# A change to a kernel

A Trainium2 kernel in raw Bass. Each change is traced through the code before it is run; then its result is given, and at the end why.

## The inputs

From the reference program:

~~~python
D_MODEL = 1024
BATCH = 1
SEQ = 256
DEPTH = 2
HEAD_DIM = 64
MEM_DIM = D_MODEL // 4
MEM_HEADS = MEM_DIM // HEAD_DIM
MEM_LEN = 256
FOX_DIM = D_MODEL - MEM_DIM
FOX_HEADS = FOX_DIM // HEAD_DIM
CONV_DIM = D_MODEL - MEM_DIM
CONV_WIDTH = 31
Q_BLOCK = 128
D_FF = ((8 * D_MODEL // 3 + 127) // 128) * 128
N_EXPERTS = 8
TOP_K = 2
EXPERT_FF = 7 * D_MODEL // 2
EXPERT_BLOCK = 128
N_FOX = (DEPTH + 1) // 2
N_CONV = DEPTH // 2
EPS = 1e-6
NEG_INF = -1e30
DEPTH_2 = 1
CHUNK = 64
N_DIFF_HEADS = 4
N_SB_HEADS = 8
DIFF_WIDTH = N_DIFF_HEADS * 2 * HEAD_DIM
SB_WIDTH = N_SB_HEADS * HEAD_DIM
MIX_WIDTH = DIFF_WIDTH + SB_WIDTH
IN_WIDTH = 3 * MIX_WIDTH
D_FF_2 = 4 * D_MODEL
ROPE_THETA = 10000.0
NORM_EPS = 1e-6
N_MOD = 6
_drawn_inputs = setup_inputs
def setup_inputs(seed=0):
    out = dict(first_inputs(seed))
    for name, value in second_inputs(seed + 1).items():
        if name != "x":
            out[name + "_2"] = value
    return out
def setup_inputs(seed=0):
    import zlib
    import numpy as np
    out = dict(_drawn_inputs(seed))
    spreads = {}
    factors = {'norm_mix': 3.631,
     'norm_mem': 8.0,
     'g_mq': 8.0,
     'g_mk': 8.0,
     'fox_g_q': 8.0,
     'fox_g_k': 7.895,
     'conv_b_in': 3.987,
     'conv_dw_b': 3.052,
     'conv_ln_g': 4.541,
     'conv_ln_b': 5.178,
     'ada_b_2': 3.416,
     'mix_norm_g_2': 8.0,
     'lambda_q1_2': 8.0,
     'lambda_k1_2': 8.0,
     'lambda_k2_2': 8.0,
     'diff_subln_g_2': 158.892,
     'ffn_norm_g_2': 18.603,
     'final_norm_g_2': 23.795}
    for name, (base, spread) in spreads.items():
        noise = np.random.default_rng([zlib.crc32(name.encode()), seed]).standard_normal(out[name].shape)
        drawn = base * np.exp(spread * noise) if base else spread * noise
        out[name] = __import__('jax').numpy.asarray(drawn.astype(out[name].dtype))
    for name, factor in factors.items():
        out[name] = (out[name] * factor).astype(out[name].dtype)
    return out
~~~

## The kernel

This version passes the check below. Parts that the changes do not touch are left out, as marked.

~~~python
from contextlib import ExitStack
import numpy as np
import concourse.bass as bass
from concourse import mybir
F32 = mybir.dt.float32
F32R = mybir.dt.float32r
I32 = mybir.dt.int32
U32 = mybir.dt.uint32
ALU = mybir.AluOpType
ACT = mybir.ActivationFunctionType
AX_X = mybir.AxisListType.X
P = 128
D = 1024
KT = D // P
T = 256
TT = T // P
# ... lines 17 to 62 left out
C_ID, C_HEAD, C_ONES = 0, P, 2 * P
C_EPS = 3 * P
C_ROT = C_EPS + 1
# ... lines 66 to 165 left out
class Sessions:
    def __init__(self):
        self.fills, self.drains, self.at = [0] * 8, [0] * 8, {}
    def add(self, name, bank, own_signal=False, own_drain=False):
        assert name not in self.at, name
        self.at[name] = (bank, self.fills[bank] + 1, self.drains[bank])
        if not own_drain:
            self.drains[bank] += 1
        if not own_signal:
            self.fills[bank] += 1
def build(nc, x_dram, mem_dram, c_dram, cst_dram, cols_dram, main_dram, moe_dram, out):
    ctx = ExitStack()
    with ctx:
# ... lines 179 to 181 left out
        def sem(name):
            if name not in sems:
                sems[name] = ctx.enter_context(nc.semaphore(name))
            return sems[name]
# ... lines 186 to 192 left out
        hT = sb("hT", [P, KT, T])
# ... lines 194 to 218 left out
        kept = sb("kept", [P, 2, TT])
# ... lines 220 to 235 left out
        def cc(at, n=P):
            return cst[:, at:at + n]
        ident, headones, ones, rot = cc(C_ID), cc(C_HEAD), cc(C_ONES), cc(C_ROT)
# ... lines 239 to 241 left out
        def view(at, a, b, base=None):
# ... lines 243 to 259 left out
        y_tok = big[:, 2048:3072]
# ... lines 261 to 263 left out
        y_kept = y_got[0]
        sq4 = big[:, 5888:7936]
        sel = view(5120, TT, CAP)
        scat = big[:, 5376:5376 + T]
# ... lines 268 to 299 left out
        S = Sessions()
        def product(name, b):
            S.add(name, b, own_signal=True)
        S.add("idle_start", 5, own_signal=True, own_drain=True)
        S.add("nsum0", 6)
        product("mk0", 7)
        S.add("idle_mem0", 3, own_signal=True, own_drain=True)
# ... lines 307 to 336 left out
        MEM_SPLITS = {4: "ci4", 5: "ci2", 6: "ci5"}
        DVE_MEM_SPLITS = {5: "ci4", 7: "ci2"}
        def add_attention(rng):
            n, a0 = len(rng), rng[0]
            for i in range(n + PV_LAG):
                if i < n:
                    S.add(f"sc{a0 + i}", (a0 + i) % 2)
                if 0 <= i - T_LAG < n:
                    S.add(f"pT{a0 + i - T_LAG}", 2 + (a0 + i) % 2)
                if 0 <= i - PV_LAG < n and (i - PV_LAG) % 2 == 0:
                    g = (a0 + i - PV_LAG) // 2
                    S.add(f"pv{g}", 4 + g % 2, own_signal=True)
        for a in fox_maps:
            S.add(f"sc{a}", 5)
            S.add(f"pT{a}", 6)
            if a % 2 == 0:
                S.add(f"pv{a // 2}", (7, 4)[a // 2 % 2], own_signal=True)
        for j in range(4):
            product(f"fo{j}", j)
        S.add("nsum2", 6)
        S.add("nrms2", 6, own_drain=True)
        S.add("idle_ffn0", 7, own_signal=True, own_drain=True)
        for c in range(FF0_CH):
            product(f"g{c}", 2 * c % 3)
            product(f"u{c}", (2 * c + 1) % 3)
        for j in range(4):
            product(f"down0_{j}", 4 + j)
        product("mk1", 1)
        S.add("nsum3", 4)
        product("mv1", 2)
        S.add("qsum8", 0)
        S.add("qrms8", 0)
        product("mq1", 3)
        for j, name in enumerate(CI_ORDER):
            product(name, 5 + j % 3)
            if j == 0:
                S.add("qsum9", 4)
                S.add("qrms9", 4)
        for j, c in enumerate(PE_CHUNKS):
            product(f"conv{c}", 6 + j % 2)
        add_attention(mem_maps)
        S.add("lnsum", 4)
        S.add("lnvar", 5)
        for j in range(4):
            product(f"co{j}", j)
        S.add("nsum4", 4)
        S.add("router", 5)
        S.add("lgT", 6)
        for j in range(4):
            S.add(f"ztok{j}", j)
        S.add("mcum", 5)
# ... lines 388 to 398 stand in the diff
        ROT_AT = {14: 0, 17: 1, 19: 2, 21: 3}
        SBH = 8
        DIFF_PAIRS = len(diff_maps) // 2
        SB_PAIRS = SBH // 2
        def pair(g):
            return (2 * g, 2 * g + 1) if 0 <= g < SB_PAIRS else ()
        for h in range(2 * len(WIN)):
            if h % 2 == 0:
                product(WIN[h // 2], 6 + h // 2 % 2)
            if h % 4 == 0:
                for i in pair(h // 4 - 2):
                    S.add(f"sbx{i}", 2 + i % 2)
                for i in pair(h // 4 - 1):
                    S.add(f"sbs{i}", i % 2)
            if h % 4 == 3 and h >= 11:
                S.add(f"sbo{h // 4 - 2}", 4, own_signal=True)
            if h in ROT_AT:
                S.add(f"rot{ROT_AT[h]}", 5)
        add_attention(diff_maps)
        product("wo0", 6)
        product("wo1", 7)
        for q in range(DIFF_PAIRS):
            S.add(f"sub{q}", 0)
            S.add(f"subr{q}", (1, 5)[q % 2])
        product("wo2", 2)
        product("wo3", 3)
        S.add("nsum6", 4)
        S.add("nrms6", 4, own_drain=True)
        S.add("idle_ffn2", 7, own_signal=True, own_drain=True)
        for c in range(FF2_CH):
            product(f"a{c}", c % 4)
        for j in range(4):
            product(f"down2_{j}", 4 + j)
        S.add("nsum7", 0)
        S.add("nrms7", 0, own_drain=True)
        ring = ((qT[:, 4:6, :], vv[:, :, 2 * T:3 * T]), (att_pT[:, 0, :], att_pT[:, 1, :]))
        def qk_squares(k):
            sq = ring[k < 2 or k >= 8][k % 2]
            return sq.rearrange("p (a b) -> p a b", a=2) if k < 2 or k >= 8 else sq
        def fox_out(g):
            at = slice(T * g, T * g + T)
            return (flat(ah)[:, at], flat(al)[:, at]) if g < 4 else [t[:, maps[2 * g]["to"], :] for t in (xh, xl)]
        def fox_pv(g):
            return bank(f"pv{g}")[:, 0:T]
        def bank(name):
            return ps[:, S.at[name][0], :]
        def claim(pe, name):
            b, _, k = S.at[name]
            if k:
                pe.wait_ge(sem(f"drained{b}"), k)
        def wait_filled(eng, name):
            b, k, _ = S.at[name]
            eng.wait_ge(sem(f"filled{b}"), k)
        def wait_drained(eng, name):
            b, _, k = S.at[name]
            eng.wait_ge(sem(f"drained{b}"), k + 1)
        def filled(name):
            return sem(f"filled{S.at[name][0]}")
# ... lines 457 to 464 stand in the diff
                eng.wait_ge(sem("sq_added"), added[-1] + 1)
            else:
                eng.wait_ge(sem("norm_sq"), 4 * k + j + 1)
        def past_moe(count, nb):
            return count if nb is None else nb * MOE_UNITS + count
        def wait_done(eng, name, nb=None):
            eng.wait_ge(sem("unit_done"), past_moe(POS[name] + 1, nb))
        def wait_loaded(eng, n, nb=None):
            turns = 16 * (n // RAW + 1)
            eng.wait_ge(sem(f"ring_loaded{n % RAW}"), turns if nb is None else nb * (16 * MOE_UNITS // RAW) + turns)
        RAW_STREAM = {name: r for r, name in enumerate(
            ("mem0", "x", "ffn0", "mem1", "mix1", "ffn1", "mix2", "ffn2", "final"))}
        SPLIT_STREAM = {name: s for s, name in enumerate(("mem0", "x", "ffn0", "mem1", "mix1", "mix2", "ffn2"))}
        def wait_raw(eng, name, k=KT - 1):
            eng.wait_ge(sem("norm_raw"), KT * RAW_STREAM[name] + k + 1)
        def wait_hi(eng, name, k=KT - 1):
            eng.wait_ge(sem("norm_hi"), KT * SPLIT_STREAM[name] + k + 1)
        POOL_TILES = {"mem0": 0, "x": 0, "ffn0": 0, "mem1": KT, "mix1": 0, "mix2": 0, "ffn2": 0}
        def wait_lo(eng, name, k=None):
            before = list(POOL_TILES)[:SPLIT_STREAM[name]]
            by_pool, mine = sum(POOL_TILES[b] for b in before), POOL_TILES[name]
            if mine and (k is None or k < mine):
                eng.wait_ge(sem("norm_lo_pool"), by_pool + (mine if k is None else k + 1))
            if mine < KT and (k is None or k >= mine):
                eng.wait_ge(sem("norm_lo_dve"), KT * len(before) - by_pool + (KT if k is None else k + 1) - mine)
        block = ctx.enter_context(nc.Block())
        @block.sync
        def _(sp):
            def load(n, nb=None):
                if n >= RAW:
                    before = UNITS[n - RAW]
                    if before not in POS:
                        sp.wait_ge(sem("ada_done"), int(before[3:]) + 1)
                    elif n >= U0 + RAW or n < U0:
                        sp.wait_ge(sem("lo_ready"), past_moe(POS[before] + 1, nb))
                    else:
                        sp.wait_ge(sem("lo_ready"), past_moe(POS0 + n - U0 - RAW + 1, nb))
                src = main_dram[n:n + 1, :, :].rearrange("a p f -> p (a f)")
                sp.dma_start(raw[:, n % RAW, :], src).then_inc(sem(f"ring_loaded{n % RAW}"), 16)
            def load_expert(j, e):
                s = (U0 + j) % RAW
                src = moe_dram[e, j:j + 1, :, :].rearrange("a b p f -> p (a b f)")
                sp.dma_start(raw[:, s, :], src).then_inc(sem(f"ring_loaded{s}"), 16)
            load(0)
            sp.dma_start(flat(mem0), mem_dram).then_inc(sem("ld_mem"), 16)
            sp.dma_start(cst[:, 0:C_ROT], cst_dram[:, 0:C_ROT]).then_inc(sem("ld_cst"), 16)
            sp.dma_start(cols[:, :], cols_dram).then_inc(sem("ld_cols"), 16)
            sp.dma_start(flat(hT), x_dram).then_inc(sem("ld_x"), 16)
            def zero_rows():
                sp.wait_ge(sem("keys_zeroed"), 1)
# ... lines 515 to 534 left out
            with sp.Fori(0, last) as i:
                e = sp.value_load(etab[0:1, bass.ds(i + 1, 1)], min_val=0, max_val=E - 1)
                for j in range(MOE_UNITS):
                    sp.wait_ge(sem("lo_ready"), i * MOE_UNITS + POS0 + MOE_UNITS + j - RAW + 1)
                    load_expert(j, bass.ds(e, 1))
                    if j == 12:
                        sp.wait_ge(sem("moe_y"), i * 2 + 3)
                        sp.dma_start(y_rows[bass.ds(i, 1), :, :].rearrange("a p f -> p (a f)"),
                                     y_tok).then_inc(sem("y_stored"), 16)
# ... lines 544 to 555 left out
        def _(pool):
# ... lines 557 to 616 left out
            pool.memset(y_tok[:, 0:1], 0.0).then_inc(sem("moe_y"), 1)
# ... lines 618 to 641 left out
            pool.tensor_tensor(marks[:, 2:4], kept[:, 0, :], kept[:, 1, :], ALU.add).then_inc(sem("y_all"), 1)
# ... lines 643 to 648 left out
            for t in range(TT):
# ... lines 650 to 655 left out
                pool.tensor_tensor(y_kept[:, t, :], y_got[0][:, t, :], y_got[1][:, t, :],
                                   ALU.add).then_inc(sem("y_kept"), 1)
            for j in range(4):
                wait_drained(pool, f"scat{j}")
# ... lines 660 to 676 left out
        def _(act):
# ... lines 678 to 892 left out
            def diagonals(first, last):
                for n in range(first, last):
# ... lines 895 to 898 left out
                    act.activation(diag[:, n % DIAG_RING, :], ident, ACT.Copy,
# ... lines 900 to 1008 left out
            def block_out(past):
                act.wait_ge(sem("y_stored"), past(16) + 1)
                for g in range(2):
                    act.activation(y_tok[:, 512 * g:512 * g + 512], ps[:, 4 + g, :],
                                   ACT.Copy).then_inc(sem("moe_y"), 1)
# ... lines 1014 to 1024 left out
            for j in range(4):
                wait_drained(act, f"scat{j}")
# ... lines 1027 to 1135 left out
        def _(pe):
# ... lines 1137 to 1146 left out
            def turn(name, pieces):
                claim(pe, name)
                for at, src in pieces:
                    ins = pe.transpose(bank(name)[:, at:at + P], src, ident)
                ins.then_inc(filled(name), 1)
            def norm_sum(k, src=sqz):
                claim(pe, f"nsum{k}")
# ... lines 1154 to 1157 left out
                ins.then_inc(filled(f"nsum{k}"), 1)
            def add_by_token(k, c, src, first=0, last=KT - 1):
                for t in range(TT):
                    at = T * c + P * t
                    ins = mm(bank(f"nsum{k}")[:, t:t + 1], src[:, at:at + P], ones[:, 0:1], start=(c == first and t == 0),
                             stop=(c == last), skip_group_check=True)
                return ins
            def norm_sum_by_token(k, idle):
                claim(pe, f"nsum{k}")
                pairs = SUM_PAIRS[k]
# ... lines 1168 to 1171 left out
                ins.then_inc(filled(f"nsum{k}"), 1)
# ... lines 1173 to 1175 left out
                claim(pe, f"nrms{k}")
                for t in range(TT):
                    ins = pe.transpose(bank(f"nrms{k}")[:, P * t:P * t + P], rcol[:, t:t + 1].broadcast_to([P, P]), ident)
                ins.then_inc(filled(f"nrms{k}"), 1)
                if idle:
                    keep_running(idle, 12)
            def head_sum(k):
                pe.wait_ge(sem("qk_sq"), k + 1)
                claim(pe, f"qsum{k}")
                for a in range(2):
                    for t in range(TT):
                        at = 4 * a + 2 * t
                        ins = mm(bank(f"qsum{k}")[:, at:at + 2], qk_squares(k)[:, a, P * t:P * t + P],
                                 headones[:, 0:P:HD], start=True, stop=True, skip_group_check=True)
                ins.then_inc(filled(f"qsum{k}"), 1)
            def head_spread(k):
                pe.wait_ge(sem("qk_rms"), k + 1)
                claim(pe, f"qrms{k}")
                for a in range(2):
                    for t in range(TT):
                        at, to = 4 * a + 2 * t, T * a + P * t
                        ins = pe.transpose(bank(f"qrms{k}")[:, to:to + P],
                                           rq_by_head[:, at:at + 2, :].rearrange("p a b -> p (a b)"), ident)
                ins.then_inc(filled(f"qrms{k}"), 1)
            def by_channels(name, nb=None, ready=None, half_done=None):
                h, l = weights(name, KT, nb)
                claim(pe, name)
                steps = [(t, k) for k in range(KT) for t in range(2)] if ready else [(t, k) for t in range(2) for k in range(KT)]
                for t, k in steps:
# ... lines 1205 to 1207 left out
                    ins = exact(bank(name)[:, T * t:T * t + T], (h[:, k, c], l[:, k, c]), (xh[:, k, :], xl[:, k, :]),
                                k == 0 and (t == 0 or not ready), k == KT - 1, skip_group_check=bool(ready))
# ... lines 1210 to 1214 left out
            def by_tokens(name, nb=None, half_done=None):
                h, l = weights(name, KT, nb)
                claim(pe, name)
# ... lines 1218 to 1225 left out
            def by_heads(name, w, n, stream):
                claim(pe, name)
# ... lines 1228 to 1230 left out
                ins.then_inc(filled(name), 1)
            def down(name, acc, c, last, count, nb=None, pair_done=None):
                if c == 0:
                    for j in range(4):
                        claim(pe, f"{acc}{j}")
# ... lines 1236 to 1238 left out
                for o in range(KT):
                    for k in range(2):
                        n = slice(P * o, P * o + P)
                        ins = exact(bank(f"{acc}{o // 2}")[:, T * (o % 2):T * (o % 2) + T], (h[:, k, n], l[:, k, n]),
                                    (a[0][:, k, :], a[1][:, k, :]), c == 0 and k == 0 and o % 2 == 0,
                                    c == last and k == 1, skip_group_check=True)
# ... lines 1245 to 1247 left out
            def keep_running(name, n):
                claim(pe, name)
                for _ in range(n):
                    pe.transpose(bank(name)[:, 0:P], ident, ident)
            claim(pe, "idle_start")
# ... lines 1253 to 1261 left out
            claim(pe, "lam")
            mm(bank("lam")[:, 0:2], ones, lam[:, 0:2], start=True, stop=True).then_inc(filled("lam"), 1)
# ... lines 1264 to 1267 left out
            claim(pe, "flT")
            for t in range(TT):
                ins = mm(bank("flT")[:, FOX_HEADS * t:FOX_HEADS * t + FOX_HEADS], forget[:, P * t:P * t + P],
                         ident[0:FOX_HEADS, 0:FOX_HEADS], start=True, stop=True)
            ins.then_inc(filled("flT"), 1)
            by_channels("mq0", ready=arriving("x"))
            head_spread(0)
            def fox_step(i):
                n = len(fox_maps)
                if i < n:
# ... lines 1278 to 1286 left out
                    claim(pe, f"sc{a}")
                    for t, (at, nk) in enumerate(((0, T), (T, T)) if full else ((0, P), (P, T))):
                        ins = mm(s[:, at:at + nk], m["q"][:, P * t:P * t + P], m["k"][:, 0:nk], start=True, stop=True)
                    ins.then_inc(filled(f"sc{a}"), 1)
                if 0 <= i - T_LAG < n:
# ... lines 1292 to 1294 left out
                    turn(f"pT{a}", [(P * c, att_p[:, a % 3, P * o:P * o + P]) for c, o in enumerate(order)])
                if 0 <= i - PV_LAG < n:
# ... lines 1297 to 1300 left out
                    if a % 2 == 0:
                        claim(pe, f"pv{g}")
# ... lines 1303 to 1305 left out
                    mm(o, m["v"][0], pT[:, 0:T], start=True, stop=False, skip_group_check=True)
                    if m["kind"] == "mem":
                        ins = mm(o, m["v"][1], pT[:, T:2 * T], start=False, stop=True, skip_group_check=True)
                    else:
                        ins = mm(o[:, P:T], m["v"][1], pT[:, T:T + P], start=False, stop=True, skip_group_check=True)
                    ins.then_inc(sem("att_pv"), 1)
            def fo_piece(j, k):
# ... lines 1313 to 1315 left out
                if k == 6:
                    claim(pe, f"fo{j}")
                for t in range(2):
                    c = slice(P * t, P * t + P)
                    ins = exact(bank(f"fo{j}")[:, T * t:T * t + T], (h[:, k, c], l[:, k, c]), fox_out(g),
                                k == 6 and t == 0, k == 5, skip_group_check=True)
                if k == 5:
                    ins.then_inc(sem("unit_done"), 1)
            def slot(h):
# ... lines 1325 to 1330 left out
                if h == 7:
                    pe.wait_ge(sem("ld_cst_rest"), 16)
                    pe.wait_ge(sem("fox_logf"), 1)
                    claim(pe, "cum")
# ... lines 1335 to 1341 left out
                    mm(cum[:, T + FOX_HEADS:T + 2 * FOX_HEADS], tri, lf[:, 1, :], start=False,
                       stop=True).then_inc(filled("cum"), 1)
# ... lines 1344 to 1358 left out
            def attention(rng, meanwhile=None):
                n, a0 = len(rng), rng[0]
                for i in range(n + PV_LAG):
                    if i < n:
# ... lines 1363 to 1365 left out
                        claim(pe, f"sc{a}")
# ... lines 1367 to 1369 left out
                        ins.then_inc(filled(f"sc{a}"), 1)
                    if 0 <= i - T_LAG < n:
# ... lines 1372 to 1374 left out
                        turn(f"pT{a}", [(P * c, att_p[:, a % 3, P * o:P * o + P]) for c, o in enumerate(order)])
                    if 0 <= i - PV_LAG < n:
                        a = a0 + i - PV_LAG
                        m, g = maps[a], a // 2
                        if a % 2 == 0:
                            claim(pe, f"pv{g}")
# ... lines 1381 to 1385 left out
                        mm(o[:, 0:T], m["v"][0], pT[:, 0:T], start=not second, stop=False, skip_group_check=True)
                        if m["kind"] == "mem":
                            ins = mm(o[:, 0:T], m["v"][1], pT[:, T:2 * T], start=False, stop=last,
                                     skip_group_check=True)
                        else:
                            ins = mm(o[:, P:T], m["v"][1], pT[:, T:T + P], start=False, stop=last,
                                     skip_group_check=True)
# ... lines 1393 to 1402 left out
            def norm_sum_of_added(k):
                claim(pe, f"nsum{k}")
# ... lines 1405 to 1407 left out
                ins.then_inc(filled(f"nsum{k}"), 1)
# ... lines 1409 to 1419 left out
            def convolve(first, last):
                for n in range(first, last):
                    c, tap = PE_CONV[n]
                    if tap == 0:
                        pe.wait_ge(sem("glu"), 2 if c == 3 else 3)
                        claim(pe, f"conv{c}")
# ... lines 1426 to 1431 left out
            def co_part(name, k0, outs, rows=None):
# ... lines 1433 to 1435 left out
                for o, k in steps:
                    n = slice(P * o, P * o + P)
                    ins = exact(bank(f"co{o // 2}")[:, T * (o % 2):T * (o % 2) + T], (h[:, k, n], l[:, k, n]),
                                (xh[:, k0 + k, :], xl[:, k0 + k, :]), first and k == 0 and o % 2 == 0,
                                last and k == 1, skip_group_check=True)
# ... lines 1441 to 1443 left out
            def lnvar(cs):
                for c in cs:
                    pe.wait_ge(sem("ln_sq"), c + 1)
                    ins = mm(bank("lnvar")[:, 0:T], ones, sqz[:, T * c:T * c + T], start=(c == 0), stop=(c == CT - 1),
                             skip_group_check=True)
                return ins
            claim(pe, "lnsum")
# ... lines 1451 to 1456 left out
            ins.then_inc(filled("lnsum"), 1)
            for g in range(mem_maps[0] // 2, mem_maps[0] // 2 + 2):
                wait_drained(pe, f"pv{g}")
            for j in range(4):
                claim(pe, f"co{j}")
            co_part("co0", CT, range(0, 2))
            claim(pe, "lnvar")
            lnvar(range(0, 3))
            lnvar(range(3, CT)).then_inc(filled("lnvar"), 1)
# ... lines 1466 to 1476 left out
            def norm_pair(k, j, src):
                if j == 0:
                    claim(pe, f"nsum{k}")
                pe.wait_ge(sem("norm_sq"), 4 * k + j + 1)
                for c in (2 * j, 2 * j + 1):
                    ins = add_by_token(k, c, src)
                if j == KT // 2 - 1:
                    ins.then_inc(filled(f"nsum{k}"), 1)
            def router_pair(j):
                if j == 0:
                    claim(pe, "router")
                    pe.wait_ge(sem("router_gained"), 1)
                wait_drained(pe, f"co{j}")
                for k in (2 * j, 2 * j + 1):
                    ins = mm(bank("router")[0:E, 0:T], router_w[:, k, :], hT[:, k, :], start=(k == 0), stop=(k == KT - 1),
                             skip_group_check=True)
                if j == KT // 2 - 1:
                    ins.then_inc(filled("router"), 1)
            for j in range(3):
                norm_pair(4, j, sq4)
                router_pair(j)
            router_pair(3)
            norm_pair(4, 3, sq4)
            claim(pe, "lgT")
            wait_drained(pe, "router")
            for t in range(TT):
                ins = mm(bank("lgT")[:, E * t:E * t + E], logits[:, P * t:P * t + P], ident[0:E, 0:E], start=True, stop=True)
            ins.then_inc(filled("lgT"), 1)
            def by_token(j):
                t = j // 2
                turn(f"ztok{j}", [(P * c, normed[:, 4 * (j % 2) + c, P * t:P * t + P]) for c in range(4)])
            wait_raw(pe, "ffn1")
            for j in range(4):
                by_token(j)
            pe.wait_ge(sem("moe_marks"), 1)
            claim(pe, "mcum")
            b = bank("mcum")
            M = plan_f[:, 0, 0:TT * E]
            mm(b[:, 0:2 * E], tri, M, start=True, stop=False, skip_group_check=True)
            mm(b[:, E:3 * E].rearrange("p (a b) -> p a b", a=2), ones,
               M[:, 0:E].unsqueeze(1).broadcast_to([P, 2, E]), start=False, stop=False, skip_group_check=True)
            mm(b[:, 2 * E:3 * E], ones, M[:, E:2 * E], start=False, stop=True,
               skip_group_check=True).then_inc(filled("mcum"), 1)
            def gather(psum, j):
                for c in range(4):
                    for t in range(TT):
                        ins = mm(psum[:, CAP * c:CAP * c + CAP], z_tok[:, t, P * (4 * j + c):P * (4 * j + c) + P],
                                 sel[:, t, :], start=(t == 0), stop=(t == TT - 1))
                return ins
            for j in range(4):
                wait_drained(pe, f"ztok{j}")
            pe.wait_ge(sem("moe_sel"), TT)
            for j in range(2):
                claim(pe, f"gather{j}")
# ... lines 1531 to 1548 stand in the diff
                def unit(j, k):
                    p = POS0 + j
                    pe.wait_ge(sem("lo_ready"), i * MOE_UNITS + p + 1)
                    return [w[:, p % SPL, :].rearrange("p (k n) -> p k n", k=k) for w in (wh, wl)]
                def spare(use):
                    b, per, at = MOE_BANK[use]
                    pe.wait_ge(sem(f"moe_drained{b}"), i * per + at + 1)
                    return ps[:, b, :], sem(f"moe_filled{b}")
                def spare_drained(use):
                    b, per, at = MOE_BANK[use]
                    pe.wait_ge(sem(f"moe_drained{b}"), i * per + at + 2)
                def turned(c):
                    pe.wait_ge(sem("moe_prod"), i * MOE_CH + c + 1)
                    psum, done = spare(f"T{c}")
                    for f in range(4):
                        ins = pe.transpose(psum[:, P * f:P * f + P], sg[:, c % 2, P * f:P * f + P], ident)
                    ins.then_inc(done, 1)
                def next_rows(g):
                    psum, done = spare(f"G{g}")
                    for f in range(4):
                        at = 512 * g + P * f
                        ins = pe.transpose(psum[:, P * f:P * f + P], x_blk[:, at:at + P], ident)
                    ins.then_inc(done, 1)
                for j, (kind, c, half) in enumerate(MOE_ORDER):
                    if j < 2:
                        b = MOE_BANK[f"G{half}"][0]
                        pe.wait_ge(sem(f"moe_drained{b}"), i * len(MOE_USES[b]) + 1)
                    if kind in "gu":
                        b = 2 * (c % 2) + (kind == "u")
                        w = unit(j, 4)
                        for k in range(4):
                            x = [t[:, 4 * half + k, :] for t in (xgh, xgl)]
                            ins = exact(ps[:, b, :], x, (w[0][:, k, :], w[1][:, k, :]), half == 0 and k == 0,
                                        half == 1 and k == 3)
                    else:
                        w = unit(j, 2)
                        if half == 0:
                            spare_drained(f"T{c}")
                            if c == 0:
                                pe.wait_ge(sem("moe_y"), i * 2 + 1)
                                for b in (4, 5):
                                    pe.wait_ge(sem(f"drained{b}"), before_moe[b])
                        for k in range(2):
                            s = slice(P * (2 * half + k), P * (2 * half + k) + P)
                            for o in range(2):
                                n = slice(512 * o, 512 * o + 512)
                                ins = exact(ps[:, 4 + o, :], (ah[:, c % 2, s], al[:, c % 2, s]),
                                            (w[0][:, k, n], w[1][:, k, n]), c == 0 and half == 0 and k == 0,
                                            c == MOE_CH - 1 and half == 1 and k == 1)
                    ins.then_inc(sem("unit_done"), 1)
                    if (kind, half) == ("g", 1) and c >= 1:
                        turned(c - 1)
                    if (kind, c) == ("d", MOE_CH - 2):
                        if half == 0:
                            turned(MOE_CH - 1)
                            pe.wait_ge(sem("x_loaded"), i * 16 + 16)
                        next_rows(half)
            for b in (6, 7):
                pe.wait_ge(sem(f"moe_drained{b}"), nb * len(MOE_USES[b]) + 1)
            pe.wait_ge(sem("last_sel"), 1)
# ... lines 1609 to 1621 stand in the diff
                    wait_drained(pe, name)
                for i in pair(g):
                    s, k, q = bank(f"sbs{i}"), kz[:, 8 + i, :], qT[:, 4 + i // 2, :]
                    claim(pe, f"sbs{i}")
                    mm(s[:, 0:T], k[:, 0:P], q, start=True, stop=True)
                    mm(s[:, T:T + P], k[:, P:T], q[:, P:T], start=True, stop=True).then_inc(filled(f"sbs{i}"), 1)
            def sb_suffix(g):
                for i in pair(g):
                    x, m = bank(f"sbx{i}"), sb_m[:, i % 2, :]
                    claim(pe, f"sbx{i}")
                    pe.wait_ge(sem("sb_masked"), 2 * (i + 1))
                    mm(x[:, 0:T], sufx, m[:, 0:T], start=True, stop=False, skip_group_check=True)
                    mm(x[:, P:T], ones, m[:, T:T + P], start=False, stop=True, skip_group_check=True)
                    mm(x[:, T:T + P], sufx, m[:, T:T + P], start=True, stop=True,
                       skip_group_check=True).then_inc(filled(f"sbx{i}"), 1)
            def sb_out(g):
                wait_drained(pe, f"sv{g // 2}")
                claim(pe, f"sbo{g}")
                for i in pair(g):
                    o = bank(f"sbo{g}")[HD * (i % 2):HD * (i % 2) + HD, :]
                    pe.wait_ge(sem("sb_probs"), 2 * (i + 1))
                    v = [vv[:, t, 512 + HD * i:512 + HD * i + HD] for t in range(TT)]
                    mm(o[:, 0:T], v[0], sb_a[:, i % 2, 0:T], start=True, stop=False, skip_group_check=True)
                    mm(o[:, P:T], v[1], sb_a[:, i % 2, T:T + P], start=False, stop=True,
                       skip_group_check=True).then_inc(sem("sb_pv"), 1)
            def beside(h):
                if h % 4 == 0:
                    if h >= 8:
                        sb_suffix(h // 4 - 2)
                    if 4 <= h < 20:
                        sb_scores(h // 4 - 1)
                if h % 4 == 3 and h >= 11:
                    sb_out(h // 4 - 2)
                if h in ROT_AT:
                    r = ROT_AT[h]
                    wait_drained(pe, ROPED[r])
                    claim(pe, f"rot{r}")
                    mm(bank(f"rot{r}"), rot, att_pT[:, r % 2, :], start=True, stop=True).then_inc(filled(f"rot{r}"), 1)
            for j, name in enumerate(WIN):
                if name[1] == "v":
                    by_tokens(name, nb, half_done=lambda: beside(2 * j))
                else:
                    by_channels(name, nb, arriving("mix2") if j == 0 else None, half_done=lambda: beside(2 * j))
                beside(2 * j + 1)
            def sub_sum(q):
                pe.wait_ge(sem("sub_sq"), q + 1)
                claim(pe, f"sub{q}")
                for t in range(TT):
                    ins = mm(bank(f"sub{q}")[:, t:t + 1], sub_q[:, q, P * t:P * t + P], ones[:, 0:1], start=True, stop=True)
                ins.then_inc(filled(f"sub{q}"), 1)
            def sub_spread(q):
                pe.wait_ge(sem("sub_rms"), q + 1)
                claim(pe, f"subr{q}")
                for t in range(TT):
                    ins = mm(bank(f"subr{q}")[:, P * t:P * t + P], sub_c[:, q, t:t + 1].broadcast_to([P, P]), ident,
                             start=True, stop=True)
                ins.then_inc(filled(f"subr{q}"), 1)
            def wo_part(name, rows, halves=range(2), first=False):
                h, l = weights(name, KT, nb)
                if first and halves[0] == 0:
                    claim(pe, name)
                for t in halves:
                    for k in rows:
# ... lines 1685 to 1692 left out
                        ins = exact(bank(name)[:, T * t:T * t + T], (h[:, k, c], l[:, k, c]), x,
                                    first and t == 0 and k == rows[0], k == DIFF_PAIRS - 1, skip_group_check=True)
# ... lines 1695 to 1730 left out
        def _(dve):
# ... lines 1732 to 1952 left out
            def add_squares(k, j):
                n = SQ_ADDS.index((k, j))
                dve.wait_ge(sem("norm_sq"), 4 * k + j + 1)
                if j > 1:
                    dve.wait_ge(sem("sq_added"), n)
                V.tensor_tensor(sqz[:, 0:512], sqz[:, 0:512], sqz[:, 512 * j:512 * j + 512],
                                ALU.add).then_inc(sem("sq_added"), 1)
            def residual(name, j):
                h2 = pair_of(hT, j)
                V.tensor_tensor(h2, h2, bank(name), ALU.add).then_inc(drained(name), 1)
            split_after("fo0")
            for j in range(3):
                wait_done(dve, f"fo{j}")
                residual(f"fo{j}", j)
            split_after("fo1")
            add_squares(2, 1)
            add_squares(2, 2)
            wait_done(dve, "fo3")
            residual("fo3", 3)
# ... lines 1972 to 1999 left out
            for j in range(4):
                wait_done(dve, f"d{FF0_CH - 1}")
                residual(f"down0_{j}", j)
            for j in (1, 2, 3):
                add_squares(3, j)
# ... lines 2005 to 2079 left out
            for j in range(4):
# ... lines 2081 to 2084 left out
                residual(f"co{j}", j)
# ... lines 2086 to 2138 left out
            link(V.tensor_tensor(lt8[0:1, 0:EXTRA, 0:E], plan_f[0:1, 15, 0:E].unsqueeze(1).broadcast_to([1, EXTRA, E]),
                                 cst[0:1, C_XI:C_XI + EXTRA * E].rearrange("p (a b) -> p a b", a=EXTRA), ALU.is_le))
            link(V.tensor_reduce(pexp[0:1, 16:16 + EXTRA], lt8[0:1, 0:EXTRA, 0:E], AX_X, ALU.add))
            link(V.tensor_scalar(pexp[0:1, 16:16 + EXTRA], pexp[0:1, 16:16 + EXTRA], float(E - 1), None, ALU.min))
            V.tensor_copy(etab[0:1, 0:E], cst[0:1, C_EI:C_EI + E])
            V.tensor_copy(etab[0:1, E:E + EXTRA], pexp[0:1, 16:16 + EXTRA]).then_inc(sem("moe_plan"), 1)
            V.tensor_copy(nbt[0:1, 0:1], pexp[0:1, 8:9])
            V.tensor_scalar(nbt[0:1, 1:2], pexp[0:1, 8:9], -1.0, None, ALU.add).then_inc(sem("moe_plan"), 1)
            dve.wait_ge(sem("gate_exp"), 1)
            link(V.tensor_scalar(pexp[:, 2:4], pexp[:, 0:2], 1.0, None, ALU.add))
            V.reciprocal(gcol[:, 0, :], pexp[:, 2:4]).then_inc(sem("moe_gates"), 1)
            dve.wait_ge(sem("moe_gates"), 1)
            V.tensor_tensor(gcol[:, 1, :], gcol[:, 0, :], pexp[:, 0:2], ALU.mult).then_inc(sem("moe_gates"), 1)
            link(V.tensor_scalar(pexp[:, 9:10], pexp[:, 8:9], -1.0, float(CAP), ALU.add, ALU.mult))
            V.tensor_scalar(klast[:, :, :], kcol[:, :, :], pexp[:, 9:10], None, ALU.subtract).then_inc(sem("moe_last"), 1)
            for j in range(2):
                dve.wait_ge(sem("gather_hi"), j + 1)
                rest(four_of(xgl, j), bank(f"gather{j}"),
                     four_of(xgh, j)).then_inc(sem(f"moe_drained{MOE_BANK[f'G{j}'][0]}"), 1)
            link(V.tensor_scalar(kept[:, :, :], kcol[:, :, :], pexp[:, 9:10], None, ALU.is_lt))
            V.tensor_tensor(gkept[:, :, :], gcol[:, :, :], kept[:, :, :], ALU.mult).then_inc(sem("moe_kept"), 1)
            link(V.tensor_tensor(kfl[:, :, :], kcol[:, :, :], kept[:, :, :], ALU.mult))
            V.tensor_copy(yidx[:, :, :], kfl[:, :, :]).then_inc(sem("moe_kept"), 1)
            dve.wait_ge(sem("moe_plan"), 2)
            nb = dve.value_load(nbt[0:1, 0:1], min_val=E, max_val=MAXBLK)
            with dve.Fori(0, nb) as i:
                def split_next(j):
                    n, p = U0 + j + SPL, POS0 + j + SPL
                    dve.wait_ge(sem("hi_ready"), i * MOE_UNITS + p + 1)
                    rest(wl[:, p % SPL, :], raw[:, n % RAW, :], wh[:, p % SPL, :]).then_inc(sem("lo_ready"), 1)
                def turned_lo(c):
                    b = MOE_BANK[f"T{c}"][0]
                    dve.wait_ge(sem("moe_hid_hi"), i * MOE_CH + c + 1)
                    rest(al[:, c % 2, :], ps[:, b, :], ah[:, c % 2, :]).then_inc(sem(f"moe_drained{b}"), 1)
                split_next(-1)
                for j, (kind, c, half) in enumerate(MOE_ORDER):
                    if (kind, half) == ("u", 1):
                        dve.wait_ge(sem("unit_done"), i * MOE_UNITS + POS0 + j + 1)
                        dve.wait_ge(sem("moe_silu"), i * MOE_CH + c + 1)
                        V.tensor_tensor(sg[:, c % 2, :], sg[:, c % 2, :], ps[:, 2 * (c % 2) + 1, :],
                                        ALU.mult).then_inc(sem("moe_prod"), 1)
                    if (kind, c, half) == ("d", MOE_CH - 2, 0):
                        turned_lo(MOE_CH - 1)
                    if j < MOE_UNITS - 1:
                        split_next(j)
                    if (kind, half) == ("g", 1) and c >= 1:
                        turned_lo(c - 1)
                    if (kind, c) == ("d", MOE_CH - 2):
                        b = MOE_BANK[f"G{half}"][0]
                        dve.wait_ge(sem("gather_hi"), i * 2 + 2 + half + 1)
# ... lines 2189 to 2198 stand in the diff
            split_lo(POS[UNITS_B[2]], nb)
            cos2 = cc(C_COS, T).unsqueeze(1).broadcast_to([P, 2, T])
            sin2 = cc(C_SIN, T).unsqueeze(1).broadcast_to([P, 2, T])
            dve.wait_ge(sem("keys_zeroed"), 2)
            def rope(r):
                j = r % 2
                scale = 1.0 if r < 2 else SCALE
                wait_drained(dve, ROPED[r])
                plain = att_pT[:, j, :].rearrange("p (a b) -> p a b", a=2)
                if r:
                    dve.wait_ge(sem("rope_done"), rope_count(r))
                wait_filled(dve, f"rot{r}")
                stt(plain, plain, scale, cos2, ALU.mult, ALU.mult)
                stt(rope_sin, bank(f"rot{r}").rearrange("p (a b) -> p a b", a=2), scale, sin2, ALU.mult,
                    ALU.mult).then_inc(drained(f"rot{r}"), 1)
                wait_drained(dve, f"rot{r}")
                if r >= 2:
                    V.tensor_tensor(qT[:, 2 * j:2 * j + 2, :], plain, rope_sin, ALU.add).then_inc(sem("rope_done"), 1)
                else:
                    V.tensor_tensor(kz[0:HD, 4 * j:4 * j + 4:2, :], plain[0:HD, :, :], rope_sin[0:HD, :, :],
                                    ALU.add).then_inc(sem("rope_done"), 1)
                    V.tensor_tensor(kz[HD:P, 4 * j + 1:4 * j + 4:2, :], plain[HD:P, :, :], rope_sin[HD:P, :, :],
                                    ALU.add).then_inc(sem("rope_done"), 1)
            def distances(g):
                for i in pair(g):
                    wait_filled(dve, f"sbs{i}")
                    if i >= 4:
                        wait_drained(dve, f"sbs{i - 4}")
                    z, l = bank(f"sbs{i}")[:, 0:3 * P], sb_l[i % 4]
                    link(V.tensor_scalar(l, z, -1.0, None, ALU.mult))
                    V.tensor_tensor(l, z, l, ALU.min).then_inc(sem("sb_abs"), 1)
            def sb_costs(g):
                for i in pair(g):
                    dve.wait_ge(sem("sb_log1p"), i + 1)
                    if i >= 2:
                        wait_filled(dve, f"sbx{i - 2}")
                    stt(sb_m[:, i % 2, :], bank(f"sbs{i}")[:, 0:3 * P], 0.0, sb_l[i % 4], ALU.max,
                        ALU.add).then_inc(sem("sb_m"), 1)
                for i in pair(g):
                    if i >= 4:
                        dve.wait_ge(sem("sb_exp"), i - 3)
                    stt(sb_b[:, i % 4, :], bank(f"sbs{i}")[:, 0:3 * P], 0.0, sb_l[i % 4], ALU.min,
                        ALU.subtract).then_inc(drained(f"sbs{i}"), 1)
            def less_suffix(g):
                for i in pair(g):
                    wait_filled(dve, f"sbx{i}")
                    wait_drained(dve, f"sbs{i}")
                    V.tensor_tensor(sb_b[:, i % 4, :], sb_b[:, i % 4, :], bank(f"sbx{i}")[:, 0:3 * P],
                                    ALU.subtract).then_inc(drained(f"sbx{i}"), 1)
            def sb_rest(g):
# ... lines 2249 to 2324 left out
            add_squares(6, 1)
            add_squares(6, 2)
# ... lines 2327 to 2343 left out
            add_squares(7, 1)
# ... lines 2345 to 2396 left out
    for at, name in ((V_MIX, "norm_mix"), (V_MEM, "norm_mem"), (V_FFN, "norm_ffn"), (V_CB, "conv_b_in"),
                     (V_DWB, "conv_dw_b"), (V_LNG, "conv_ln_g"), (V_LNB, "conv_ln_b"), (V_MIX2, "mix_norm_g_2"),
                     (V_FFN2, "ffn_norm_g_2"), (V_FIN2, "final_norm_g_2"), (V_SUB, "diff_subln_g_2"),
                     (V_ADA, "ada_b_2"), (V_TAP, "conv_dw")):
        put(at, A[name])
    for at, name in ((V_FGQ, "fox_g_q"), (V_FGK, "fox_g_k"), (V_GMQ, "g_mq"), (V_GMK, "g_mk")):
# ... lines 2403 to 2428 left out
~~~

## The check

Each version is built for the chip and then run in the instruction-level simulator with its race detector on. The run must end, and the outputs must be finite and agree with the reference within bounds. A version can fail by a data race, a semaphore race, a deadlock, NaN or inf, wrong values, a read of memory that it has not written, or a refusal by the build. The simulator fills memory that was never written with NaN and refuses most reads of bytes that still belong to an earlier tile. The race detector takes semaphore waits and drains, with what follows from them, as order. Queue order serves between TensorE's matmuls and transposes, except in the row-tile case below; on another engine it does not order a compute instruction's write after an earlier compute instruction's read, whatever the distance. It also counts as data races, when nothing orders them, two engines on one PSUM bank and 32-partition quadrant, reads included; two matmuls from different row tiles of one tiling mode into one bank and quadrant; and two Pool instructions in which different Q7 cores both read or both write the same 16 partitions, the cores being counted from each operand's start partition. A wait on an engine's compute instruction covers its earlier compute instructions. Most reads of SBUF or PSUM bytes last written under another tensor's name are refused, padding included.

## Change 1, to the kernel above

~~~diff
--- before.py
+++ after.py
@@ -388,11 +388,13 @@
         for j in range(2):
             S.add(f"gather{j}", MOE_BANK[f"G{j}"][0], own_drain=True)
         before_moe = list(S.drains)
+        S.add("scatT", 1)
         for j in range(4):
-            S.add(f"scat{j}", (6, 7, 4, 5)[j])
-        S.add("scatT", 1)
-        S.add("nsum5", 0)
-        S.add("nrms5", 0, own_drain=True)
+            S.add(f"kept{j}", (2, 3, 6, 7)[j])
+        for j in range(4):
+            S.add(f"scat{j}", (0, 4, 5, 1)[j])
+        S.add("nsum5", 2)
+        S.add("nrms5", 2, own_drain=True)
         S.add("idle_mix2", 7, own_signal=True, own_drain=True)
         ROPED = ("dk0", "dk1", "dq0", "dq1")
         WIN = UNITS_B[:12]
@@ -457,8 +459,8 @@
         def drained(name):
             return sem(f"drained{S.at[name][0]}")
         BY_TOKEN = (2, 4, 5, 6, 7)
-        SQ_ADDS = [(2, 1), (2, 2), (3, 1), (3, 2), (3, 3), (5, 1), (6, 1), (6, 2), (7, 1)]
-        SUM_PAIRS = {2: (0, 3), 5: (2, 0, 3), 6: (0, 3), 7: (0, 2, 3)}
+        SQ_ADDS = [(2, 1), (2, 2), (3, 1), (3, 2), (3, 3), (6, 1), (6, 2), (7, 1)]
+        SUM_PAIRS = {2: (0, 3), 5: (0, 1, 2, 3), 6: (0, 3), 7: (0, 2, 3)}
         def squares_in(eng, k, j):
             added = [n for n, (norm, _) in enumerate(SQ_ADDS) if norm == k]
             if j == 0 and added:
@@ -1531,18 +1533,16 @@
                 gather(bank(f"gather{j}"), j).then_inc(filled(f"gather{j}"), 1)
             pe.wait_ge(sem("moe_plan"), 2)
             nb = pe.value_load(nbt[0:1, 0:1], min_val=E, max_val=MAXBLK)
-            def tokens_of_earlier_blocks(psum, j):
+            def tokens_of_earlier_blocks(j):
+                turn(f"kept{j}", [(T * c + P * t, y_kept[:, t, P * (2 * j + c):P * (2 * j + c) + P])
+                                  for c in range(2) for t in range(TT)])
+            def scatter(j):
+                claim(pe, f"scat{j}")
                 for c in range(2):
                     o = 2 * j + c
-                    for t in range(TT):
-                        at = T * c + P * t
-                        mm(psum[:, at:at + P], y_kept[:, t, P * o:P * o + P], ident, start=(c == 0 and t == 0), stop=False, skip_group_check=True)
-            def scatter(psum, j):
-                for c in range(2):
-                    o = 2 * j + c
-                    ins = mm(psum[:, T * c:T * c + T], y_tok[:, P * o:P * o + P], scat, start=False, stop=True,
+                    ins = mm(bank(f"scat{j}")[:, T * c:T * c + T], y_tok[:, P * o:P * o + P], scat, start=True, stop=True,
                              skip_group_check=True)
-                return ins
+                ins.then_inc(filled(f"scat{j}"), 1)
             for b in (0, 1, 2, 3, 6, 7):
                 pe.wait_ge(sem(f"drained{b}"), before_moe[b])
             with pe.Fori(0, nb) as i:
@@ -1609,13 +1609,11 @@
             turn("scatT", [(P * t, last_sel[:, t, :]) for t in range(TT)])
             pe.wait_ge(sem("y_kept"), TT)
             for j in range(4):
-                if j == 2:
-                    pe.wait_ge(sem("moe_y"), nb * 2 + 1)
-                claim(pe, f"scat{j}")
-                tokens_of_earlier_blocks(bank(f"scat{j}"), j)
+                tokens_of_earlier_blocks(j)
             wait_drained(pe, "scatT")
+            pe.wait_ge(sem("moe_y"), nb * 2 + 1)
             for j in range(4):
-                scatter(bank(f"scat{j}"), j).then_inc(filled(f"scat{j}"), 1)
+                scatter(j)
             norm_sum_by_token(5, "idle_mix2")
             def sb_scores(g):
                 for name in (f"sq{g // 2}", f"sk{g // 2}"):
@@ -2189,10 +2187,10 @@
                         rest(four_of(xgl, half), ps[:, b, :], four_of(xgh, half)).then_inc(sem(f"moe_drained{b}"), 1)
             wait_filled(dve, "scatT")
             V.tensor_copy(scat, bank("scatT")[:, 0:T]).then_inc(drained("scatT"), 1)
-            for j in range(4):
-                wait_filled(dve, f"scat{j}")
-                residual(f"scat{j}", j)
-            add_squares(5, 1)
+            for part in ("kept", "scat"):
+                for j in range(4):
+                    wait_filled(dve, f"{part}{j}")
+                    residual(f"{part}{j}", j)
             root = norm_rms_by_token(5)
             dve.wait_ge(sem("gs_ready"), 1)
             norm_shifted("mix2", gs[:, 0, :], root, 0)
~~~

### Trace

1. The diff, hunk by hunk.
 - Sessions: `scatT` (bank 1) is now added first. New `kept0..3` use banks 2, 3, 6, 7. `scat0..3` move from 6, 7, 4, 5 to 0, 4, 5, 1. `nsum5` and `nrms5` move from bank 0 to bank 2.
 - `SQ_ADDS` loses (5, 1), so later indices fall by one. `SUM_PAIRS[5]` becomes (0, 1, 2, 3).
 - PE helpers: earlier blocks' tokens go through `turn` (transposes) into `kept{j}`. `scatter(j)` claims its own bank and uses `start=True`.
 - PE tail: four kept turns, `wait_drained(pe, "scatT")`, `moe_y` ≥ 2nb+1, then four scatters.
 - DVE: eight residuals, four from kept banks and then four from scat banks. `add_squares(5, 1)` is gone.

2. Session counts. Let `before_moe[b]` be Bb. `scatT` claims B1 and brings bank 1 to B1+1. `kept0..3` claim B2, B3, B6, B7. `scat0` claims B0, `scat1` B4, `scat2` B5, and `scat3` claims B1+1, the drain of `scatT`. `nsum5` claims B2+1, the drain of `kept0`. Each new name has one fill by PE (`turn` or `scatter`) and one drain by `residual`, which matches `add` with neither flag set. Later sessions compute their counts from the same lists. The counts balance.

3. Are banks 2 and 3 free of MoE traffic when the kept turns start? Products use `b = 2 * (c % 2) + (kind == "u")`. EXPERT_FF = 3584 makes seven 512-wide chunks, so c = 5 is the last to use banks 2 and 3 and c = 6 the last to use 0 and 1. `turned(6)` waits `moe_prod` ≥ 7i+7. DVE raises that after reading the u bank and after `moe_silu`, so both evacuations are covered for every earlier chunk. This closes banks 0 to 3. Banks 6 and 7 are closed by `pe.wait_ge(sem(f"moe_drained{b}"), nb * len(MOE_USES[b]) + 1)`.

4. Banks 4 and 5 hold the last block's output, read by ACT in `block_out`. Its two copies raise `moe_y`; with Pool's memset the total after nb blocks is 2nb+1. PE waits for exactly that before any scatter, and `scat1` and `scat2` are the only new users. The banks are free, and `y_tok` is complete for all four scatters.

5. Operands of the turns. `y_kept[:, t, P*(2j+c) : +P]` is [128, 128]. For j = 3, c = 1 the columns are 896 to 1023, inside D. Destinations are 0, 128, 256 and 384, filling 512 fp32, one bank. `pe.wait_ge(sem("y_kept"), TT)` stands before them. The layout matches the old `T * c + P * t`. Operands and shapes hold.

6. Does `start=True` on both halves of `scatter` lose a sum? Each matmul is its own complete group over 256 columns. The second clears bits but not data, as the Trainium skill's PSUM page states, and nothing accumulates afterwards. The earlier-block part now arrives through a separate add, so the arithmetic is h + kept + scat. No wrong value comes from here.

7. Squares of norm 5. With (5, 1) removed, `added` is empty for k = 5, so `squares_in` takes the `norm_sq` branch at 20+j+1 for j = 0..3. PE now reads pair 1 directly instead of through the folded sum. The (6, 1) addition moves from index 6 to 5, and exactly one earlier increment of `sq_added` has gone. How `first` and `last` are passed, and what guards the reuse of `sqz`, is in omitted lines.

8. Deadlock? The kept turns need pre-MoE drains and `y_kept`. DVE copies `scatT` before the kept residuals. Scatters need `scatT` drained and `moe_y`. DVE's scat residuals come last. ACT and Pool wait on scat drains after their block work. There is no cycle in the printed lines.

9. The new DVE pair on `hT`. `residual` is `V.tensor_tensor(h2, h2, bank(name), ALU.add).then_inc(drained(name), 1)`. The sequence is:
 - kept0 reads and writes pair 0, raising drained2;
 - kept1, kept2 and kept3 do the same for pairs 1 to 3, raising drained3, drained6 and drained7;
 - scat0 reads and writes pair 0 again.
 
 Is kept0 ordered before scat0? Between them DVE waits for filled3, filled6, filled7 and filled0 (kept1, kept2, kept3, scat0). None is DVE's own signal.

10. Do those waits imply kept0's completion through PE? The fill of `kept1` follows a claim of B3, `kept2` B6 and `kept3` B7, all pre-MoE values. The fill of `scat0` follows `wait_drained(pe, "scatT")`, raised by the copy issued before kept0. It also follows `moe_y`, raised by Pool's memset and ACT's block copies, and claim B0. No wait names B2+1. The first printed PE wait on it is `claim(pe, f"nsum{k}")` for `nsum5`, after all the scatters.

11. The same for the other pairs. scat1 needs kept1's drain of bank 3, and its fill claims only B4. scat2 (pair 2) claims B5. scat3 claims B1+1, again only the `scatT` copy. Pool and ACT wait for `scat{j}` drains, which lie after the accesses in question. So on all four pairs nothing carries kept's completion to scat.

12. Does DVE queue order close it? The check says that outside TensorE queue order does not order a write after an earlier read, whatever the distance; scat0's write of pair 0 follows kept0's read of it. There is also a read after a write. The Trainium skill's VectorE page says the DRAIN does not make a same-engine read-after-write safe without a semaphore. It also reports one intervening DVE op removing the staleness in measurement, and here three intervene. Values would therefore probably come out right, but the required ordering is still absent.

13. Might `V` or `residual` hide a self-wait? `residual` is printed whole and contains none. The neighbouring code adds explicit ones where DVE rereads its own output: `link(...)`, `dve.wait_ge(sem("sq_added"), n)`, and `wait_drained(dve, f"sbs{i}")` in `less_suffix`, which stands some instructions after the write. `V`'s definition is omitted; these explicit waits are evidence against an implicit one. In the old version each pair got a single residual here, so no such wait was needed.

14. Weighing. Banks, counts, shapes and sums hold on the printed lines. The one fault is the second in-place add on each pair of `hT`, with no semaphore path from the first; it is present on every schedule. The forecast is a data race on `hT` between the kept and scat residuals on the Vector engine. The remaining doubt is whether the detector accepts that distance or an unseen wrapper orders the pair.

Verdict before the run: it fails with a data race (chance of passing: 13 in 100).

### Result

The version failed with a data race.

~~~text
RaceCondition: Single-core race (core 0)
READ(hT) without proper synchronization with prior op WRITE(hT) which is DVE instruction #1018, but this READ is only synchronized with DVE instructions through #1017.
Prior Instruction I-12224 : DVE TensorTensor wait:S[filled2]>=4 out=[dt.float32@hT_set:[[2048, 128], [1, 512]]] in=[dt.float32@hT_set:[[2048, 128], [1, 512]], dt.float32@ps_set+1024:[[4096, 128], [1, 512]]] op=AluOpType.add  update:S[drained2]++1
Current Instruction I-12232 : DVE TensorTensor wait:S[filled0]>=6 out=[dt.float32@hT_set:[[2048, 128], [1, 512]]] in=[dt.float32@hT_set:[[2048, 128], [1, 512]], dt.float32@ps_set:[[4096, 128], [1, 512]]] op=AluOpType.add  update:S[drained0]++1
~~~

## Trying a fix

Steps 9 to 12 found it: prior I-12224 (#1018, filled2>=4, bank 2) is kept0's residual; current I-12232 (filled0>=6) is scat0's, rereading pair 0 of hT. DVE is known complete only through #1017. Each scat residual needs its kept drain awaited.

~~~diff
--- before.py
+++ after.py
@@ -2191,4 +2191,6 @@
                 for j in range(4):
                     wait_filled(dve, f"{part}{j}")
+                    if part == "scat":
+                        wait_drained(dve, f"kept{j}")
                     residual(f"{part}{j}", j)
             root = norm_rms_by_token(5)
~~~

The four waits, on banks 2, 3, 6 and 7, order each pair's second add after its first. Each count is raised by an earlier DVE instruction that needs nothing later, so no cycle arises. The next use of those banks claims the same drain, so later increments are ordered. The remaining risk is a hidden fault: the reuse of sqz after dropping add_squares(5, 1), or an omitted line that assumes the old banks. A pass is likely. Chance of passing: 87 in 100.

The patched version passed the check.

The pass confirms that the waits on the kept drains close the race on all four pairs; the patched version was not run on a chip. The patch cures the fault: each scat residual waits for the earlier add on its own pair, and no part of the change is given up. The feared faults, reuse of `sqz` and left-out lines tied to the old banks, did not show. No other printed place needs the mend.

## Why change 1 failed

The rule comes from the message and the check: DVE program order does not stand in for a wait, here for a read after a write. In the first kernel each pair had a single residual in this stage, so no second residual reread a sum that a first had just written.

On a chip, harm is unlikely but not run: the Trainium skill's VectorE page measured that one intervening DVE op removes the stale read, and three intervene here. That is a measurement of particular cases, not a guarantee.

The trace in hindsight. The forecast was right. Steps 9 to 11 decided it, and the message confirms them for pair 0. Step 12 puts the write after a read first and the read after a write second; the message reports the latter. Step 13 inferred the omitted `V` from its neighbours; the message shows no hidden self-wait. Step 3's seven chunks rest on `MOE_CH`, whose value is not printed. The patched version keeps the banks, the `start=True` scatters and the shortened `SQ_ADDS`; its pass in the simulator covers the left-out lines that step 7 names.

To carry over. When a change splits one in-place add into two passes on the Vector engine, or on any other engine but TensorE, trace whether the second pass's waits imply completion of the first pass on the same slice; fills from PE need not carry it.
